# A change to a kernel

A Trainium2 kernel in Tile. Each change is traced through the code before it is run; then its result is given, and at the end why.

## The inputs

From the reference program:

~~~python
D_MODEL = 1024
BATCH = 1
SEQ = 256
DEPTH = 2
HEAD_DIM = 64
MEM_LEN = 256
MEM_HEADS = 4
MEM_WIDTH = MEM_HEADS * HEAD_DIM
MIX_WIDTH = D_MODEL
CONV_CH = MIX_WIDTH - MEM_WIDTH
CONV_WIDTH = 31
SWA_Q_HEADS = 12
SWA_KV_HEADS = 4
SWA_GROUP = SWA_Q_HEADS // SWA_KV_HEADS
SWA_Q_WIDTH = SWA_Q_HEADS * HEAD_DIM
SWA_KV_WIDTH = SWA_KV_HEADS * HEAD_DIM
WINDOW = 128
BLOCK = 128
D_FF_DENSE = 2816
N_EXPERTS = 8
TOP_K = 2
D_FF_EXPERT = 3584
N_EVEN = (DEPTH + 1) // 2
N_ODD = DEPTH // 2
RMS_EPS = 1e-6
LN_EPS = 1e-5
ALIBI_MAX_BIAS = 8.0
NEG_INF = -1e30
kernel_name = "hybrid_conformer_swa_alibi_mem_moe"
_drawn_inputs = setup_inputs
def setup_inputs(seed: int = 0) -> dict:
    key = jax.random.key(seed)
    ks = iter(jax.random.split(key, 40))
    f32 = jnp.float32
    def nrm(shape, scale):
        return jax.random.normal(next(ks), shape, f32) * scale
    def gain(shape):
        return 1.0 + 0.05 * jax.random.normal(next(ks), shape, f32)
    D = D_MODEL
    return {
        "x": nrm((BATCH, SEQ, D), 1.0),
        "mem": nrm((BATCH, MEM_LEN, D), 1.0),
        "mem_norm_g": gain((D,)),
        "w_mem_kv": nrm((D, 2 * MEM_WIDTH), D ** -0.5),
        "mem_k_norm_g": gain((HEAD_DIM,)),
        "cv_attn_norm_g": gain((N_EVEN, D)),
        "cv_w_in": nrm((N_EVEN, D, 2 * CONV_CH + MEM_WIDTH), D ** -0.5),
        "cv_b_glu": nrm((N_EVEN, 2 * CONV_CH), 0.02),
        "cv_dw_w": nrm((N_EVEN, CONV_WIDTH, CONV_CH), CONV_WIDTH ** -0.5),
        "cv_dw_b": nrm((N_EVEN, CONV_CH), 0.02),
        "cv_ln_g": gain((N_EVEN, CONV_CH)),
        "cv_ln_b": nrm((N_EVEN, CONV_CH), 0.02),
        "cv_memq_norm_g": gain((N_EVEN, HEAD_DIM)),
        "cv_w_out": nrm((N_EVEN, MIX_WIDTH, D), MIX_WIDTH ** -0.5),
        "cv_ffn_norm_g": gain((N_EVEN, D)),
        "cv_w_gate": nrm((N_EVEN, D, D_FF_DENSE), D ** -0.5),
        "cv_w_up": nrm((N_EVEN, D, D_FF_DENSE), D ** -0.5),
        "cv_w_down": nrm((N_EVEN, D_FF_DENSE, D), D_FF_DENSE ** -0.5),
        "sw_attn_norm_g": gain((N_ODD, D)),
        "sw_w_in": nrm((N_ODD, D, SWA_Q_WIDTH + 2 * SWA_KV_WIDTH + MEM_WIDTH), D ** -0.5),
        "sw_q_norm_g": gain((N_ODD, HEAD_DIM)),
        "sw_k_norm_g": gain((N_ODD, HEAD_DIM)),
        "sw_sinks": nrm((N_ODD, SWA_Q_HEADS), 0.5),
        "sw_memq_norm_g": gain((N_ODD, HEAD_DIM)),
        "sw_w_out": nrm((N_ODD, MIX_WIDTH, D), MIX_WIDTH ** -0.5),
        "sw_ffn_norm_g": gain((N_ODD, D)),
        "sw_router": nrm((N_ODD, D, N_EXPERTS), D ** -0.5),
        "sw_we_gate": nrm((N_ODD, N_EXPERTS, D, D_FF_EXPERT), D ** -0.5),
        "sw_we_up": nrm((N_ODD, N_EXPERTS, D, D_FF_EXPERT), D ** -0.5),
        "sw_we_down": nrm((N_ODD, N_EXPERTS, D_FF_EXPERT, D), D_FF_EXPERT ** -0.5),
    }
def setup_inputs(seed=0):
    import zlib
    import numpy as np
    out = dict(_drawn_inputs(seed))
    spreads = {}
    factors = {'mem_norm_g': 4.867,
     'mem_k_norm_g': 8.0,
     'cv_memq_norm_g': 8.0,
     'sw_q_norm_g': 3.713,
     'sw_k_norm_g': 4.366,
     'sw_memq_norm_g': 8.0,
     'sw_sinks': 64.0}
    for name, (base, spread) in spreads.items():
        noise = np.random.default_rng([zlib.crc32(name.encode()), seed]).standard_normal(out[name].shape)
        drawn = base * np.exp(spread * noise) if base else spread * noise
        out[name] = __import__('jax').numpy.asarray(drawn.astype(out[name].dtype))
    for name, factor in factors.items():
        out[name] = (out[name] * factor).astype(out[name].dtype)
    return out
~~~

## The kernel

This version passes the check below. Parts that the changes do not touch are left out, as marked.

~~~python
from contextlib import ExitStack
import concourse.bass as bass
import concourse.tile as tile
from concourse import mybir
from concourse._compat import with_exitstack
F32 = mybir.dt.float32
F32R = mybir.dt.float32r
BF16 = mybir.dt.bfloat16
I32 = mybir.dt.int32
U32 = mybir.dt.uint32
AF = mybir.ActivationFunctionType
OP = mybir.AluOpType
AX = mybir.AxisListType
PSUM = bass.MemoryType.PSUM
P = 128
S = 256
D = 1024
KD = D // P
CH = 768
NCT = CH // P
CW = 31
HD = 64
FF = 2816
NE = 8
FE = 3584
FC = 512
QH = 12
KVH = 4
RMS_EPS = 1e-6
LN_EPS = 1e-5
BIG = 1e30
RAW = 6
SPLIT = 4
# ... lines 34 to 36 left out
PIECES = 2
LOWPOOL = ((0, 1), (1, 0))
LN_FIRST = (0, 1)
LN_ORDER = (0, 1, 2, 3, 4, 5)
# ... lines 41 to 48 left out
):
    nc = tc.nc
    act, dve, pool, pe, sp = nc.scalar, nc.vector, nc.gpsimd, nc.tensor, nc.sync
    consts = ctx.enter_context(tc.tile_pool(name="consts", bufs=1))
    raw = ctx.enter_context(tc.tile_pool(name="raw", bufs=RAW))
    split = ctx.enter_context(tc.tile_pool(name="split", bufs=SPLIT))
    sm = ctx.enter_context(tc.tile_pool(name="sm", bufs=4))
    xp = ctx.enter_context(tc.tile_pool(name="xp", bufs=2))
    turns = ["raw"]
    def raw_tile():
        tag = turns[0]
        turns.append(turns.pop(0))
        return dict(raw=raw, whi=split, wlo=split).get(tag, xp).tile([P, 2048], F32, name="raw", tag=tag,
                                                          bufs=dict(raw=RAW, xn=1, whi=SPLIT, wlo=SPLIT).get(tag))
    def load_rows(src, nk):
        t = raw_tile()
        v = t.rearrange("p (k n) -> p k n", k=nk)
        sp.dma_start(v, src.rearrange("(k p) n -> p k n", p=P))
        return v
    def halves(v, low=None, pieces=PIECES, after=None):
        k, n = v.shape[1], v.shape[2]
        hi = split.tile([P, 2048], F32R, name="whi", tag="whi").rearrange("p (k n) -> p k n", k=k)
        lo = split.tile([P, 2048], F32R, name="wlo", tag="wlo").rearrange("p (k n) -> p k n", k=k)
        step = k // pieces
        with ExitStack() as pins:
            for ins in after or ():
                pins.enter_context(tc.issue_after(ins))
            for i in range(0, k, step):
                act.copy(hi[:, i:i + step], v[:, i:i + step])
                (low or dve).tensor_tensor(lo[:, i:i + step], v[:, i:i + step], hi[:, i:i + step].bitcast(F32),
                                           op=OP.subtract)
        return hi, lo
    def mm3(ps, a, b, first, last):
        ah, al = a
        bh, bl = b
        pe.matmul(ps, ah, bh, start=first, stop=False)
        pe.matmul(ps, al, bh, start=False, stop=False)
        pe.matmul(ps, ah, bl, start=False, stop=last)
# ... lines 87 to 89 left out
    ident = consts.tile([P, P], F32, name="ident")
    pool.memset(ident, 0.0)
    pool.affine_select(ident, ident, pattern=[[-1, P]], compare_op=OP.not_equal, fill=1.0, base=0,
                       channel_multiplier=1)
    neghalf = consts.tile([P, 16], F32, name="neghalf")
    pool.memset(neghalf, -0.5)
    ones = consts.tile([P, P], F32, name="ones")
    pool.memset(ones, 1.0)
    offs = {}
    def param_rows(tile_, items, r0, todo):
        first = r0
        for name, src, n in items:
# ... lines 102 to 112 left out
    n0 = param_rows(rows0, (("cvg", cv_attn_norm_g, D), ("bglu", cv_b_glu, 2 * CH)), 0, first)
    for dst, src in first:
        sp.dma_start(dst, src)
    cols = consts.tile([P, P], F32, name="cols")
    def col(name, k=0):
        return cols[:, offs[name] + k:offs[name] + k + 1]
# ... lines 119 to 122 left out
    def powneghalf(ss, n, eps):
        ms = sm.tile([P, 16], F32, name="ms", tag="ms")
        r = sm.tile([P, 16], F32, name="rs", tag="rs")
        pool.tensor_scalar(ms[:, :n], ss, eps, None, op0=OP.add)
        pool.tensor_tensor(r[:, :n], ms[:, :n], neghalf[:, :n], op=OP.pow)
        return r
    def first_sum(ssum, t, src, junk):
        act.activation(junk, src, AF.Square, accum_out=ssum[:, t, 0:1])
        pool.tensor_scalar(ssum[:, t, 1:2], ssum[:, t, 0:1], D * RMS_EPS, None, op0=OP.add)
    def token_rstd(ssum, t, src, junk):
        dve.tensor_tensor_reduce(junk, src, src, 1.0, ssum[:, t, 1:2], op0=OP.mult, op1=OP.add,
                                 accum_out=ssum[:, t, 2:3])
        r = sm.tile([P, 1], F32, name="rt", tag="rt")
        pool.tensor_tensor(r, ssum[:, t, 2:3], neghalf[:, 0:1], op=OP.pow)
        return r
    with ExitStack() as ph:
        big = ph.enter_context(tc.tile_pool(name="big", bufs=1, reuse_waits="tile"))
        wk = ph.enter_context(tc.tile_pool(name="wk", bufs=2, reuse_waits="tile"))
        psb = ph.enter_context(tc.tile_pool(name="psb", bufs=2, space=PSUM))
        psx = []
        def bank(tag, name):
            if tag in ("mm", "tp"):
                return psb.tile([P, 512], F32, name=name, tag=tag)
            return psx[-1].tile([P, 512], F32, name=name, tag=tag,
                                bufs=dict(sc=2, cv=1, o=1, acc=4, so=1)[tag])
        def phase(name):
# ... lines 149 to 151 left out
            psx.append(pstack.enter_context(tc.tile_pool(name=name, bufs=1, space=PSUM, reuse_waits="tile")))
        pstack = ph.enter_context(ExitStack())
        def new_sums():
            return sm.tile([P, 2, 3], F32, name="ssum", tag="ssum")
        def junk_tile():
            return wk.tile([P, 512], BF16, name="junk", tag="hsq")
        def pair_tile(name):
            hi = xp.tile([P, KD, S], F32R, name=name + "h", tag="xh")
            lo = xp.tile([P, KD, S], F32R, name=name + "l", tag="xl")
            return hi, lo
        last = []
        def normed_T(src, rs, g, dst=None):
            xn = dst or xp.tile([P, 2, D], F32, name="xn", tag="xn", bufs=1)
            for t in range(2):
                for n in range(2):
                    dve.tensor_scalar_mul(xn[:, t, n * 512:(n + 1) * 512], src[:, t, n * 512:(n + 1) * 512],
                                          rs[t][:, 0:1])
            hi, lo = pair_tile("x")
            for kk in range(KD // 2):
                b = bank("tp", "xt").rearrange("p (a n) -> p a n", a=2)
                for t in range(2):
                    for a in range(2):
                        pe.transpose(b[:, a, t * P:(t + 1) * P], xn[:, t, (2 * kk + a) * P:(2 * kk + a + 1) * P],
                                     ident)
                for a in range(2):
                    k = 2 * kk + a
                    e0 = act.activation(hi[:, k, :], b[:, a, :], AF.Identity, scale=col(g, k))
                    e1 = dve.scalar_tensor_tensor(lo[:, k, :], b[:, a, :], col(g, k), hi[:, k, :].bitcast(F32),
                                                  op0=OP.mult, op1=OP.subtract)
            last[:] = [e0.ins, e1.ins]
            return hi, lo
        def norm_heads(ps3, nh, dsts):
            sq = wk.tile([P, 512], F32, name="hsq", tag="hsq").rearrange("p (n d) -> p n d", d=HD)[:, :nh, :]
            act.activation(sq, ps3, AF.Square)
            ss = sm.tile([P, 16], F32, name="hss", tag="hss")
            dve.reduce_sum(ss[:, :nh], sq, axis=AX.X)
            r = powneghalf(ss[:, :nh], nh, HD * RMS_EPS)
            for i0, cnt, dst in dsts:
                dve.tensor_tensor(dst, ps3[:, i0:i0 + cnt, :],
                                  r[:, i0:i0 + cnt, None].to_broadcast([P, cnt, HD]), op=OP.mult)
        def heads_T(src, npair, g, dst, t):
            b = bank("tp", "ht")
            for q in range(npair):
                pe.transpose(b[:, q * P:(q + 1) * P], src[:, q * P:(q + 1) * P], ident)
            act.activation(dst[:, 0:npair, t * P:(t + 1) * P],
                           b[:, :npair * P].rearrange("p (q n) -> p q n", q=npair), AF.Identity, scale=col(g))
# ... lines 198 to 206 stand in the diff
                s = big1.tile([P, 2, S + 1], F32, name="s", tag="s", bufs=2)
# ... lines 208 to 229 stand in the diff
                    o = (t * 2 + par) * P
# ... lines 231 to 251 stand in the diff
            if n == 0:
                first_sum(ssum, t, hs, junk_tile())
            else:
                return token_rstd(ssum, t, hs, junk_tile())
        def project_out(unit, cT, order):
            ssum = new_sums()
            for n in range(2):
                acc = [bank("mm", f"wo{t}") for t in range(2)]
                w = []
                for i, t in ((0, 0), (0, 1), (1, 0), (1, 1)) if n == 0 else ((0, 0), (1, 0), (0, 1), (1, 1)):
                    if len(w) == i:
                        w.append(unit(n, i))
                    for j in range(4):
                        mm3(acc[t], [c[:, order[4 * i + j], t * P:(t + 1) * P] for c in cT],
                            [c[:, j, :] for c in w[i]], i == 0 and j == 0, i == 1 and j == 3)
                rs = [add_residual(acc[t], t, n, ssum) for t in range(2)]
            return rs
        phase("ps0")
        l0 = ExitStack()
        big0 = l0.enter_context(tc.tile_pool(name="big0", bufs=1, reuse_waits="tile"))
        wk0 = l0.enter_context(tc.tile_pool(name="wk0", bufs=2, reuse_waits="tile"))
        dram = l0.enter_context(tc.tile_pool(name="ud", bufs=1, space=bass.MemoryType.DRAM))
        sum0 = new_sums()
        for t in range(2):
            first_sum(sum0, t, h[:, t, 0:512], junk_tile())
        rs0 = [token_rstd(sum0, t, h[:, t, 512:], junk_tile()) for t in range(2)]
        pc = bank("tp", "pc")
# ... lines 279 to 281 left out
        x0 = normed_T(h, rs0, "cvg")
        PAD = CW - 1
        GT = 8
        UW = PAD + S + 6
        u = big0.tile([P, NCT, UW], F32, name="u")
        pool.memset(u[:, :, :PAD], 0.0)
        pool.memset(u[:, :, PAD + S:], 0.0)
        ud = dram.tile([NCT, P, UW], F32, name="ud")
        eye4 = consts.tile([P, 32], F32, name="eye4")
        pool.tensor_tensor(eye4, ident[:, 0:32], ident[:, 32:64], op=OP.add)
        for q in range(2, 4):
            pool.tensor_tensor(eye4, eye4, ident[:, 32 * q:32 * (q + 1)], op=OP.add)
        pick = big0.tile([P, 2], F32, name="pick")
        pool.memset(pick, 0.0)
        for q in range(4):
            pool.memset(pick[q * 32:q * 32 + 1, q // 2:q // 2 + 1], 1.0)
        w4 = big0.tile([P, GT, 4 * NCT], F32, name="w4")
        cv = big0.tile([P, NCT, S], F32, name="cv")
        rows1 = consts.tile([P, P], F32, name="rows1")
        n1 = n0
        win = [load_rows(cv_w_in[0][:, 0:256], KD), load_rows(cv_w_in[0][:, CH:CH + 256], KD)]
        taps = [cv[:96, 0, i * P:(i + 1) * P] for i in range(2)]
        pool.memset(taps[1], 0.0)
        small = []
        for q in range(GT):
            nj = min(4, CW - 4 * q)
            small.append((taps[q // 4][(q % 4) * 24:(q % 4 + 1) * 24, :nj * 32].rearrange("r (j n) -> r j n", n=32),
                          cv_dw_w[0][4 * q:4 * q + nj, :].rearrange("j (r n) -> r j n", n=32)))
        n1 = param_rows(rows1, (("memg", mem_norm_g, D), ("dwb", cv_dw_b, CH), ("lng", cv_ln_g, CH),
                                ("lnb", cv_ln_b, CH), ("hmk", mem_k_norm_g, HD), ("hmq0", cv_memq_norm_g, HD),
                                ("ffg", cv_ffn_norm_g, D), ("swg", sw_attn_norm_g, D),
                                ("hsq", sw_q_norm_g, HD), ("hsk", sw_k_norm_g, HD),
                                ("hmq1", sw_memq_norm_g, HD)), n0, small)
        for i in range(1, 3):
            for o in (0, CH):
                for dst, src in small[:5]:
                    sp.dma_start(dst, src)
                del small[:5]
                win.append(load_rows(cv_w_in[0][:, o + i * 256:o + (i + 1) * 256], KD))
# ... lines 321 to 380 stand in the diff
                    k == 0, k == KD - 1)
# ... lines 382 to 446 stand in the diff
            if i == 0:
                sp.dma_start(t[:, 0:2, :], w[:, 6:8, :])
                sp.dma_start(t[:, 2:4, :], w[:, 0:2, :])
# ... lines 450 to 456 stand in the diff
        phase("psf")
        acc = [[bank("acc", f"ff{t}{n}") for n in range(2)] for t in range(2)]
        NB = FF // 256
        def ff_down(i, hid):
            w = halves(load_rows(cv_w_down[0][i * 256:(i + 1) * 256, :], 2))
            for t in range(2):
                for n in range(2):
                    for j in range(2):
                        mm3(acc[t][n], [m[:, j, t * P:(t + 1) * P] for m in hid],
                            [m[:, j, n * 512:(n + 1) * 512] for m in w],
                            i == 0 and j == 0, i == NB - 1 and j == 1)
        prev = None
        for i in range(NB):
            wg = halves(load_rows(cv_w_gate[0][:, i * 256:(i + 1) * 256], KD), after=last if i == 1 else None)
            wu = halves(load_rows(cv_w_up[0][:, i * 256:(i + 1) * 256], KD), after=last if i == 1 else None)
            hh = wkf.tile([P, 2, S], F32R, name="hh", tag="hh")
            hl = wkf.tile([P, 2, S], F32R, name="hl", tag="hl")
            for j in range(2):
                pg, pu = bank("mm", "fg")[:, :S], bank("mm", "fu")[:, :S]
                for ps, w in ((pg, wg), (pu, wu)):
                    for k in range(KD):
                        mm3(ps, [m[:, k, j * P:(j + 1) * P] for m in w], [m[:, k, :] for m in xf],
                            k == 0, k == KD - 1)
                sg = wkf.tile([P, S], F32, name="fsg", tag="sg")
                act.activation(sg, pg, AF.Silu)
                hx = wkf.tile([P, S], F32, name="hx", tag="hx")
# ... lines 483 to 493 left out
        c1 = pair_tile("d")
        big1 = ph.enter_context(tc.tile_pool(name="big1", bufs=1, reuse_waits="tile"))
        dist = big1.tile([P, S], F32, name="dist")
        pool.iota(dist, pattern=[[-1, S]], base=P, channel_multiplier=1, allow_small_or_imprecise_dtypes=True)
        pool.affine_select(dist, dist, pattern=[[-1, S]], compare_op=OP.is_ge, fill=BIG, base=P,
                           channel_multiplier=1)
        pool.affine_select(dist, dist, pattern=[[1, S]], compare_op=OP.is_ge, fill=BIG, base=-1,
                           channel_multiplier=-1)
        kTs = big1.tile([P, 2, S], F32, name="kTs")
        vs_ = big1.tile([P, 2, 256], F32, name="vsw")
        q1T = big1.tile([P, 6, S], F32, name="q1T")
        mq1T = big1.tile([P, 2, S], F32, name="mq1T")
# ... lines 506 to 508 left out
                :, j0:j0 + cnt, par, :]
        for blk in (2, 1, 0):
            w = [halves(load_rows(sw_w_in[0][i * 512:(i + 1) * 512, blk * 512:(blk + 1) * 512], 4),
                        after=last if blk == 1 else None) for i in range(2)]
            pin = [bank("sc" if blk == 1 else "mm", "pin") for t in range(2)]
            for i in range(2):
                for t in range(2):
                    for k in range(4 * i, 4 * i + 4):
                        mm3(pin[t], [m[:, k, t * P:(t + 1) * P] for m in x1], [m[:, k % 4, :] for m in w[i]],
                            k == 0, k == KD - 1)
            for t in range(2):
                ps = pin[t]
                p3 = ps.rearrange("p (n d) -> p n d", d=HD)
                if blk == 2:
                    act.copy(vs_[:, t, :], ps[:, :256])
                    qn = wk.tile([P, 256], F32, name="qn", tag="kn")
                    norm_heads(p3[:, 4:8, :], 4, [(0, 4, qn.rearrange("p (n d) -> p n d", d=HD))])
                    heads_T(qn, 2, "hmq1", mq1T, t)
                elif blk == 1:
                    kn = wk.tile([P, 256], F32, name="kn", tag="kn")
                    norm_heads(p3, 8, [(0, 1, qdst(t, 1, 0, 2, 1)), (1, 3, qdst(t, 1, 1, 0, 3)),
                                       (4, 4, kn.rearrange("p (n d) -> p n d", d=HD))])
                    heads_T(kn, 2, "hsk", kTs, t)
                else:
                    norm_heads(p3, 8, [(0, 3, qdst(t, 0, 0, 0, 3)), (3, 3, qdst(t, 0, 1, 0, 3)),
                                       (6, 2, qdst(t, 1, 0, 0, 2))])
                    heads_T(qn1[t][:, :384], 3, "hsq", q1T[:, 0:3, :], t)
# ... lines 536 to 542 stand in the diff
                b = bank("so", "so").rearrange("p (q n) -> p q n", n=P)
# ... lines 544 to 553 stand in the diff
            t = raw_tile().rearrange("p (k n) -> p k n", k=4)
            w = sw_w_out[0][:, n * 512:(n + 1) * 512]
            def part(j0, kp, i0, cnt):
                for par in range(2):
                    b0 = (6 * kp + 3 * par + i0) * HD
                    sp.dma_start(t[par * HD:(par + 1) * HD, j0:j0 + cnt, :],
                                 w[b0:b0 + cnt * HD, :].rearrange("(k p) n -> p k n", p=HD))
            if i == 0:
                sp.dma_start(t[:, 0:2, :], w[CH:, :].rearrange("(k p) n -> p k n", p=P))
                part(2, 0, 0, 2)
            else:
                part(0, 0, 2, 1)
                part(1, 1, 0, 3)
            return halves(t)
        rs2 = project_out(unit1, c1, wo_order)
    with ExitStack() as ph:
        one = ph.enter_context(tc.tile_pool(name="one", bufs=1, reuse_waits="tile"))
        ga = ExitStack()
        wk = ga.enter_context(tc.tile_pool(name="mwk", bufs=2, reuse_waits="tile"))
        rts = ExitStack()
        rt = rts.enter_context(tc.tile_pool(name="rt", bufs=1, reuse_waits="tile"))
        prt = rts.enter_context(tc.tile_pool(name="prt", bufs=4, space=PSUM, reuse_waits="tile"))
        bank = None
        def bank(name):
            return prt.tile([P, 512], F32, name=name, tag="t")
        gain = rt.tile([P, D], F32, name="gain")
        sp.dma_start(gain, bass.AP(tensor=sw_ffn_norm_g.tensor, offset=sw_ffn_norm_g.offset, ap=[[0, P], [1, D]]))
# ... lines 581 to 628 left out
        before = one.tile([P, NE, NE], F32, name="before")
        pool.memset(before, 1.0)
        pool.affine_select(before, before, pattern=[[1, NE], [-1, NE]], compare_op=OP.is_ge, fill=0.0, base=-1,
                           channel_multiplier=0)
# ... lines 633 to 647 left out
        for kk in range(KD // 2):
# ... lines 649 to 654 left out
            for k in range(2 * kk, 2 * kk + 2):
                q = k % 4
                pe.matmul(plt[q * 32:(q + 1) * 32, :], router[:, k, :], xT[:, k, :], start=(k < 4), stop=(k >= 4),
                          tile_position=(0, q * 32))
# ... lines 659 to 702 left out
        pfix = psm.enter_context(tc.tile_pool(name="pfix", bufs=1, space=PSUM, reuse_waits="tile"))
        pt = psm.enter_context(tc.tile_pool(name="pt", bufs=3, space=PSUM, reuse_waits="tile"))
        mwk = ga.enter_context(tc.tile_pool(name="mwk2", bufs=1, reuse_waits="tile"))
        def bank(name):
            return pt.tile([P, 512], F32, name=name, tag="t")
        def fixed(name):
            return pfix.tile([P, 512], F32, name=name)
        pa, pb, po = fixed("pa"), fixed("pb"), fixed("po")
        py = [fixed(f"py{n}") for n in range(2)]
# ... lines 712 to 731 left out
        def permuted(dst, src):
            n = src.shape[1]
            pr = one.tile([P, 2, NE, NE], F32, name="pr", tag="pr")
# ... lines 735 to 737 left out
        def turns_of():
            pr = one.tile([P, 2, NE, NE], F32, name="pr", tag="pr")[:, 0]
# ... lines 740 to 831 left out
        def down(p, hT, w):
            for q in range(BLK):
                o = q * P if q < 4 else (q - 4) * P + HD
                for n in range(2):
                    pe.matmul(py[n][n * HD:(n + 1) * HD, :], hT[:, o:o + HD], w[q // 2][:, q % 2, n * 512:(n + 1) * 512],
                              start=(p == 0 and q == 0), stop=(p == NR - 1 and q == BLK - 1),
                              tile_position=(0, n * HD))
# ... lines 839 to 873 left out
        with tc.manual_schedule(engines={mybir.EngineType.PE}):
# ... lines 875 to 914 left out
        wk = ph.enter_context(tc.tile_pool(name="owk", bufs=1, reuse_waits="tile"))
        pgu = ph.enter_context(tc.tile_pool(name="pgu", bufs=4, space=PSUM, reuse_waits="tile"))
        py = ph.enter_context(tc.tile_pool(name="py", bufs=2, space=PSUM, reuse_waits="tile"))
        pt = ph.enter_context(tc.tile_pool(name="ot", bufs=2, space=PSUM, reuse_waits="tile"))
        def bank(name):
            return pt.tile([P, 512], F32, name=name, tag="t")
# ... lines 921 to 987 left out
def kernel(**inputs):
# ... lines 989 to 995 left out
    for name in _INS:
        a = _np.ascontiguousarray(inputs[name])
        arrays[f"in_{name}_dram"] = a
        args.append(nc.dram_tensor(f"in_{name}_dram", a.shape, _mybir.dt.from_np(a.dtype), kind="ExternalInput").ap())
    for i, (shape, dtype) in enumerate(_OUTS):
        dt = _mybir.dt.from_np(_np.dtype(dtype))
        args.append(nc.dram_tensor(f"out_{i}_dram", shape, dt, kind="ExternalOutput").ap())
# ... lines 1003 to 1006 left out
~~~

## The check

Each version is built for the chip and then run in the instruction-level simulator with its race detector on. The run must end, and the outputs must be finite and agree with the reference within bounds. A version can fail by a data race, a semaphore race, a deadlock, NaN or inf, wrong values, a read of memory that it has not written, or a refusal by the build. The simulator fills memory that was never written with NaN and refuses most reads of bytes that still belong to an earlier tile. Tile gives a tile its slot at its first write; tiles of one tag take their slots in the order in which the code first writes them, while other ready work may be reordered; a deadlock over slots is found when the kernel is built. The race detector takes semaphore waits and drains, with what follows from them, as order. Queue order serves between TensorE's matmuls and transposes, except in the row-tile case below; on another engine it does not order a compute instruction's write after an earlier compute instruction's read, whatever the distance. It also counts as data races, when nothing orders them, two engines on one PSUM bank and 32-partition quadrant, reads included; two matmuls from different row tiles of one tiling mode into one bank and quadrant; and two Pool instructions in which different Q7 cores both read or both write the same 16 partitions, the cores being counted from each operand's start partition. A wait on an engine's compute instruction covers its earlier compute instructions. Most reads of SBUF or PSUM bytes last written under another tensor's name are refused, padding included.

## Change 1, to the kernel above

~~~diff
--- before.py
+++ after.py
@@ -198,9 +198,10 @@
         big1 = None
         def attend(qT, kT, v, nt, dst, slopes=None, sink=None):
             nk = nt * P
-            sc = [bank("sc", f"sc{par}") for par in range(2)]
+            b = bank("sc", "sc").rearrange("p (a n) -> p a n", a=2)
+            sc = [b[:, par, :nk] for par in range(2)]
             for par in range(2):
-                pe.matmul(sc[par][:, :nk], qT(par), kT(par), start=True, stop=True)
+                pe.matmul(sc[par], qT(par), kT(par), start=True, stop=True)
             ne = nk
             nm = sm.tile([P, 2], F32, name="nm", tag="nm")
             if slopes is not None:
@@ -208,22 +209,22 @@
                 ne = nk + 1
                 pool.tensor_copy(s[:, :, nk:nk + 1], sink[:, :, None])
                 for par in range(2):
-                    dve.scalar_tensor_tensor(s[:, par, :nk], dist[:, S - nk:], -slopes[par], sc[par][:, :nk],
+                    dve.scalar_tensor_tensor(s[:, par, :nk], dist[:, S - nk:], -slopes[par], sc[par],
                                              op0=OP.mult, op1=OP.add)
-                sc = [s[:, 0, :], s[:, 1, :]]
+                sc = [s[:, 0, :ne], s[:, 1, :ne]]
                 dve.tensor_reduce(nm, s[:, :, :ne], axis=AX.X, op=OP.max, negate=True)
             else:
-                for par in range(2):
-                    dve.tensor_reduce(nm[:, par:par + 1], sc[par][:, :ne], axis=AX.X, op=OP.max, negate=True)
+                dve.tensor_reduce(nm, b[:, :, :nk], axis=AX.X, op=OP.max, negate=True)
             den = sm.tile([P, 2], F32, name="den", tag="den")
             pr = wk.tile([P, 2, S + 1], F32, name="pr", tag="pr")
             for par in range(2):
-                act.activation(pr[:, par, :ne], sc[par][:, :ne], AF.Exp, bias=nm[:, par:par + 1],
+                act.activation(pr[:, par, :ne], sc[par], AF.Exp, bias=nm[:, par:par + 1],
                                accum_out=den[:, par:par + 1])
             rden = sm.tile([P, 2], F32, name="rden", tag="rden")
             dve.reciprocal(rden, den)
             for par in range(2):
                 dve.tensor_scalar_mul(pr[:, par, :nk], pr[:, par, :nk], rden[:, par:par + 1])
+            yield
             b = bank("tp", "pt")
             for t in range(nt):
                 for par in range(2):
@@ -231,21 +232,25 @@
                     pe.transpose(b[:, o:o + P], pr[:, par, t * P:(t + 1) * P], ident)
             pT = wk.tile([P, 512], F32, name="pT", tag="pT")
             act.copy(pT[:, :nt * 2 * P], b[:, :nt * 2 * P])
+            yield
             for par in range(2):
                 for t in range(nt):
                     o = (t * 2 + par) * P
                     pe.matmul(dst[par * HD:(par + 1) * HD, :], v(par, t), pT[:, o:o + P],
                               start=(t == 0), stop=(t == nt - 1))
+            yield
         def evac_pair(hi, lo, ps, low=None):
             act.copy(hi, ps)
             (low or dve).tensor_tensor(lo, ps, hi.bitcast(F32), op=OP.subtract)
-        def mem_attend(qT, cT, n):
-            b = bank("o", "mo").rearrange("p (q n) -> p q n", n=P)
-            for q in range(2):
-                attend(lambda par: qT[par * HD:(par + 1) * HD, q, n * P:(n + 1) * P],
-                       lambda par: mkT[par * HD:(par + 1) * HD, q, :],
-                       lambda par, t: mv[:, t, (2 * q + par) * HD:(2 * q + par + 1) * HD], 2, b[:, q, :])
-            evac_pair(cT[0][:, 6:8, n * P:(n + 1) * P], cT[1][:, 6:8, n * P:(n + 1) * P], b[:, 0:2, :])
+        def mem_attend(qT, cT, n, b):
+            b = b.rearrange("p (q n) -> p q n", n=P)
+            pairs = [attend(lambda par, q=q: qT[par * HD:(par + 1) * HD, q, n * P:(n + 1) * P],
+                            lambda par, q=q: mkT[par * HD:(par + 1) * HD, q, :],
+                            lambda par, t, q=q: mv[:, t, (2 * q + par) * HD:(2 * q + par + 1) * HD], 2, b[:, q, :])
+                     for q in range(2)]
+            def done():
+                evac_pair(cT[0][:, 6:8, n * P:(n + 1) * P], cT[1][:, 6:8, n * P:(n + 1) * P], b[:, 0:2, :])
+            return pairs, done
         def add_residual(ps, t, n, ssum):
             hs = h[:, t, n * 512:(n + 1) * 512]
             dve.tensor_tensor(hs, ps, hs, op=OP.add)
@@ -321,60 +326,111 @@
         assert not small
         memx = raw_tile().rearrange("p (t d) -> p t d", t=2)
         sp.dma_start(memx, mem[0].rearrange("(t p) d -> p t d", p=P))
-        for i in range(3):
-            wa, wg = [halves(m, pool if (i, j) in LOWPOOL else None, after=None)
-                      for j, m in enumerate(win[2 * i:2 * i + 2])]
-            for j in range(2):
-                c = 2 * i + j
-                pa, pg = bank("mm", "pa")[:, :S], bank("sc", "pg")[:, :S]
-                for ps, w in ((pa, wa), (pg, wg)):
-                    for k in range(KD):
-                        mm3(ps, [m[:, k, j * P:(j + 1) * P] for m in w], [m[:, k, :] for m in x0],
-                            k == 0, k == KD - 1)
-                sg = wk0.tile([P, S], F32, name="sg", tag="sg")
-                act.activation(sg, pg, AF.Sigmoid, bias=col("bglu", NCT + c))
-                dve.scalar_tensor_tensor(u[:, c, PAD:PAD + S], pa, col("bglu", c), sg, op0=OP.add, op1=OP.mult)
-                act.dma_start(ud[c], u[:, c, :])
-        pw = bank("tp", "pw")
-        for q in range(2):
-            pe.transpose(pw[:, q * 96:(q + 1) * 96], taps[q], ident[:96, :96])
-        dve.tensor_copy(w4.rearrange("p g r -> p (g r)"), pw[:, :192])
-        pc = bank("tp", "pc")
-        pe.transpose(pc[:, :n1 - n0], rows1[:n1 - n0, :], ident[:n1 - n0, :n1 - n0])
-        dve.tensor_copy(cols[:, n0:n1], pc[:, :n1 - n0])
-        for name, n, f in (("memg", KD, 32.0), ("ffg", KD, 32.0), ("swg", KD, 32.0),
-                           ("hmk", 1, 8.0), ("hsk", 1, 8.0)):
-            c = cols[:, offs[name]:offs[name] + n]
-            dve.tensor_scalar_mul(c, c, f)
         sinks = consts.tile([P, QH], F32, name="sinks")
-        sp.dma_start(sinks, bass.AP(tensor=sw_sinks.tensor, offset=sw_sinks.offset, ap=[[0, P], [1, QH]]))
         router0 = consts.tile([P, KD, NE], F32, name="router0")
-        sp.dma_start(router0, sw_router[0].rearrange("(k p) e -> p k e", p=P))
-        summ = new_sums()
-        for t in range(2):
-            first_sum(summ, t, memx[:, t, 0:512], junk_tile())
-        rsm = [token_rstd(summ, t, memx[:, t, 512:], junk_tile()) for t in range(2)]
-        mT = normed_T(memx, rsm, "memg", memx)
+        shelf = xp.tile([P, 2048], F32, name="bands", tag="xn", bufs=1)
+        T = shelf[:, :1024].rearrange("p (g q n) -> p g q n", g=GT, q=4)
+        mean = shelf[:, 1024:1024 + S]
+        csq = [shelf[:, 1280 + i * S:1280 + (i + 1) * S] for i in range(2)]
         mkT = big.tile([P, 2, S], F32, name="mkT")
         mv = big.tile([P, 2, 256], F32, name="mv")
-        wkv = [halves(load_rows(w_mem_kv[i * 512:(i + 1) * 512, :], 4)) for i in range(2)]
-        pkv = [bank("mm", "pkv") for t in range(2)]
-        for i in range(2):
+        c0 = pair_tile("c")
+        q0T = big0.tile([P, 2, S], F32, name="mqT")
+        halfs = {}
+        shifted = {}
+        def glu(c):
+            i, j = c // 2, c % 2
+            if j == 0:
+                halfs["glu"] = [halves(m, pool if (i, q) in LOWPOOL else None)
+                                for q, m in enumerate(win[2 * i:2 * i + 2])]
+            pa, pg = bank("mm", "pa")[:, :S], bank("sc", "pg")[:, :S]
+            for ps, w in zip((pa, pg), halfs["glu"]):
+                for k in range(KD):
+                    mm3(ps, [m[:, k, j * P:(j + 1) * P] for m in w], [m[:, k, :] for m in x0],
+                        k == 0, k == KD - 1)
+            sg = wk0.tile([P, S], F32, name="sg", tag="sg")
+            act.activation(sg, pg, AF.Sigmoid, bias=col("bglu", NCT + c))
+            dve.scalar_tensor_tensor(u[:, c, PAD:PAD + S], pa, col("bglu", c), sg, op0=OP.add, op1=OP.mult)
+            act.dma_start(ud[c], u[:, c, :])
+        def shift(c):
+            shifted[c] = wk0.tile([P, 4, UW - 4], F32, name="sh", tag="sh", bufs=1)
+            for q in range(4):
+                act.dma_start(shifted[c][:, q, :], bass.AP(tensor=ud.tensor, offset=ud[c, 32 * q, 0:1].offset,
+                                                           ap=[[1, 4], [UW, 32], [1, UW - 4]]))
+        def small_params():
+            pw = bank("tp", "pw")
+            for q in range(2):
+                pe.transpose(pw[:, q * 96:(q + 1) * 96], taps[q], ident[:96, :96])
+            dve.tensor_copy(w4.rearrange("p g r -> p (g r)"), pw[:, :192])
+            pc = bank("tp", "pc")
+            pe.transpose(pc[:, :n1 - n0], rows1[:n1 - n0, :], ident[:n1 - n0, :n1 - n0])
+            dve.tensor_copy(cols[:, n0:n1], pc[:, :n1 - n0])
+            for name, n, f in (("memg", KD, 32.0), ("ffg", KD, 32.0), ("swg", KD, 32.0),
+                               ("hmk", 1, 8.0), ("hsk", 1, 8.0)):
+                cc = cols[:, offs[name]:offs[name] + n]
+                dve.tensor_scalar_mul(cc, cc, f)
+        def conv(c):
+            pool.tensor_tensor(T, eye4[:, None, None, :].to_broadcast([P, GT, 4, 32]),
+                               w4[:, :, 4 * c:4 * c + 4, None].to_broadcast([P, GT, 4, 32]), op=OP.mult)
+            sh = shifted[c]
+            pcv = bank("cv", "pcv")[:, :S]
+            for g in range(GT):
+                for q in range(4):
+                    pe.matmul(pcv[q * 32:(q + 1) * 32, :], T[:, g, q, :], sh[:, q, 4 * g:4 * g + S],
+                              start=(g == 0), stop=(g == GT - 1), tile_position=(0, q * 32))
+            act.activation(cv[:, c, :], pcv, AF.Identity, bias=col("dwb", c))
+        def conv_mean():
+            pm = bank("tp", "pmean")[:, :S]
+            for i, c in enumerate(LN_FIRST):
+                pe.matmul(pm, ones, cv[:, c, :], start=(i == 0), stop=(i == len(LN_FIRST) - 1))
+            act.mul(mean, pm, 1.0 / (len(LN_FIRST) * P))
+        def conv_sums(i):
+            c = LN_ORDER[i]
+            dve.tensor_tensor(cv[:, c, :], cv[:, c, :], mean, op=OP.subtract)
+            sq = csq[i % 2]
+            act.activation(sq, cv[:, c, :], AF.Square)
+            for q, src in ((i % 2, cv[:, c, :]), (2 + i % 2, sq)):
+                pe.matmul(pst[q * 32:(q + 1) * 32, :], ones[:, 0:32], src, start=(i < 2), stop=(i >= NCT - 2),
+                          tile_position=(0, q * 32))
+        def conv_rstd():
+            st = wk0.tile([P, S], F32, name="st", tag="sg")
+            act.copy(st, pst)
+            pcl = bank("tp", "pcl")
             for t in range(2):
-                for k in range(4 * i, 4 * i + 4):
-                    mm3(pkv[t], [m[:, k, t * P:(t + 1) * P] for m in mT], [m[:, k % 4, :] for m in wkv[i]],
-                        k == 0, k == KD - 1)
-        for t in range(2):
-            ps = pkv[t]
+                pe.matmul(pcl[:, 2 * t:2 * t + 2], st[:, t * P:(t + 1) * P], pick, start=True, stop=True)
+            pcl = pcl[:, 0:4].rearrange("p (t q) -> p q t", q=2)
+            mr = sm.tile([P, 2], F32, name="mr", tag="mr")
+            dve.tensor_scalar_mul(mr, pcl[:, 0, :], 1.0 / CH)
+            m2 = sm.tile([P, 2], F32, name="m2", tag="m2")
+            dve.tensor_tensor(m2, mr, mr, op=OP.mult)
+            vs = sm.tile([P, 2], F32, name="vs", tag="vs")
+            dve.scalar_tensor_tensor(vs, pcl[:, 1, :], 1.0 / CH, m2, op0=OP.mult, op1=OP.subtract)
+            rv = powneghalf(vs, 2, LN_EPS)
+            dve.tensor_tensor(mr, mr, rv[:, :2], op=OP.mult)
+            return mr, rv
+        def conv_spread(mr, rv):
+            pbc = bank("cv", "pbc")
+            for i, v in enumerate((rv, mr)):
+                for t in range(2):
+                    pe.matmul(pbc[:, i * S + t * P:i * S + (t + 1) * P], v[:, t:t + 1].to_broadcast([P, P]), ident,
+                              start=True, stop=True)
+            for c in range(NCT):
+                y = cv[:, c, :]
+                dve.tensor_tensor(y, y, pbc[:, :S], op=OP.mult)
+                dve.tensor_tensor(y, y, pbc[:, S:], op=OP.subtract)
+                act.activation(y, y, AF.Silu, scale=col("lng", c), bias=col("lnb", c))
+                evac_pair(c0[0][:, c, :], c0[1][:, c, :], y, pool)
+        def mem_kv(mT, wkv, t):
+            ps = bank("mm", "pkv")
+            for k in range(KD):
+                mm3(ps, [m[:, k, t * P:(t + 1) * P] for m in mT], [m[:, k % 4, :] for m in wkv[k // 4]],
+                    k == 0, k == KD - 1)
             act.copy(mv[:, t, :], ps[:, 256:])
             kn = wk.tile([P, 256], F32, name="kn", tag="kn")
             norm_heads(ps[:, :256].rearrange("p (n d) -> p n d", d=HD), 4,
                        [(0, 4, kn.rearrange("p (n d) -> p n d", d=HD))])
-            heads_T(kn, 2, "hmk", mkT, t)
-        c0 = pair_tile("c")
-        wq = halves(load_rows(cv_w_in[0][:, 2 * CH:], KD))
-        q0T = big0.tile([P, 2, S], F32, name="mqT")
-        for t in range(2):
+            return kn
+        def mem_q(wq, t):
             ps = bank("mm", "pmq")
             for k in range(KD):
                 mm3(ps[:, :256], [m[:, k, t * P:(t + 1) * P] for m in x0], [m[:, k, :] for m in wq],
@@ -382,65 +438,7 @@
             qn = wk.tile([P, 256], F32, name="qn", tag="kn")
             norm_heads(ps[:, :256].rearrange("p (n d) -> p n d", d=HD), 4,
                        [(0, 4, qn.rearrange("p (n d) -> p n d", d=HD))])
-            heads_T(qn, 2, "hmq0", q0T, t)
-        for n in range(2):
-            mem_attend(q0T, c0, n)
-        bands = xp.tile([P, 2, GT, 4, 32], F32, name="bands", tag="xn", bufs=1)
-        for c in range(NCT):
-            T = bands[:, c % 2]
-            pool.tensor_tensor(T, eye4[:, None, None, :].to_broadcast([P, GT, 4, 32]),
-                               w4[:, :, 4 * c:4 * c + 4, None].to_broadcast([P, GT, 4, 32]), op=OP.mult)
-            sh = [wk0.tile([P, UW - 4], F32, name="sh", tag="sh", bufs=6) for _ in range(4)]
-            for q in range(4):
-                act.dma_start(sh[q], bass.AP(tensor=ud.tensor, offset=ud[c, 32 * q, 0:1].offset,
-                                                  ap=[[1, 4], [UW, 32], [1, UW - 4]]))
-            pcv = bank("cv", "pcv")[:, :S]
-            for g in range(GT):
-                for q in range(4):
-                    pe.matmul(pcv[q * 32:(q + 1) * 32, :], T[:, g, q, :], sh[q][:, 4 * g:4 * g + S],
-                              start=(g == 0), stop=(g == GT - 1), tile_position=(0, q * 32))
-            act.activation(cv[:, c, :], pcv, AF.Identity, bias=col("dwb", c))
-        pm = bank("sc", "pmean")[:, :S]
-        for i, c in enumerate(LN_FIRST):
-            pe.matmul(pm, ones, cv[:, c, :], start=(i == 0), stop=(i == len(LN_FIRST) - 1))
-        mean = wk0.tile([P, S], F32, name="mean", tag="sg")
-        act.mul(mean, pm, 1.0 / (len(LN_FIRST) * P))
-        pst = bank("sc", "pst")[:, :S]
-        for i, c in enumerate(LN_ORDER):
-            dve.tensor_tensor(cv[:, c, :], cv[:, c, :], mean, op=OP.subtract)
-            sq = wk0.tile([P, S], F32, name="csq", tag="sg")
-            act.activation(sq, cv[:, c, :], AF.Square)
-            for q, src in ((i % 2, cv[:, c, :]), (2 + i % 2, sq)):
-                pe.matmul(pst[q * 32:(q + 1) * 32, :], ones[:, 0:32], src, start=(i < 2), stop=(i >= NCT - 2),
-                          tile_position=(0, q * 32))
-        st = wk0.tile([P, S], F32, name="st", tag="sg")
-        act.copy(st, pst)
-        pcl = bank("o", "pcl")
-        for t in range(2):
-            pe.matmul(pcl[:, 2 * t:2 * t + 2], st[:, t * P:(t + 1) * P], pick, start=True, stop=True)
-        pcl = pcl[:, 0:4].rearrange("p (t q) -> p q t", q=2)
-        mr = sm.tile([P, 2], F32, name="mr", tag="mr")
-        dve.tensor_scalar_mul(mr, pcl[:, 0, :], 1.0 / CH)
-        m2 = sm.tile([P, 2], F32, name="m2", tag="m2")
-        dve.tensor_tensor(m2, mr, mr, op=OP.mult)
-        vs = sm.tile([P, 2], F32, name="vs", tag="vs")
-        dve.scalar_tensor_tensor(vs, pcl[:, 1, :], 1.0 / CH, m2, op0=OP.mult, op1=OP.subtract)
-        rv = powneghalf(vs, 2, LN_EPS)
-        dve.tensor_tensor(mr, mr, rv[:, :2], op=OP.mult)
-        pbc = bank("o", "pbc")
-        for t in range(2):
-            pe.matmul(pbc[:, t * P:(t + 1) * P], rv[:, t:t + 1].to_broadcast([P, P]), ident, start=True, stop=True)
-        for t in range(2):
-            pe.matmul(pbc[:, S + t * P:S + (t + 1) * P], mr[:, t:t + 1].to_broadcast([P, P]), ident,
-                      start=True, stop=True)
-        for c in range(NCT):
-            y = cv[:, c, :]
-            dve.tensor_tensor(y, y, pbc[:, :S], op=OP.mult)
-            dve.tensor_tensor(y, y, pbc[:, S:], op=OP.subtract)
-            act.activation(y, y, AF.Silu, scale=col("lng", c), bias=col("lnb", c))
-            evac_pair(c0[0][:, c, :], c0[1][:, c, :], y, pool)
-        l0.close()
-        wo_order = (6, 7, 0, 1, 2, 3, 4, 5)
+            return qn
         def unit0(n, i):
             t = raw_tile().rearrange("p (k n) -> p k n", k=4)
             w = cv_w_out[0][:, n * 512:(n + 1) * 512].rearrange("(k p) n -> p k n", p=P)
@@ -450,7 +448,97 @@
             else:
                 sp.dma_start(t, w[:, 2:6, :])
             return halves(t)
-        rsf = project_out(unit0, c0, wo_order)
+        with tc.manual_schedule(engines={mybir.EngineType.PE}):
+            pst = bank("o", "pst")[:, :S]
+            glu(0)
+            glu(1)
+            small_params()
+            sp.dma_start(sinks, bass.AP(tensor=sw_sinks.tensor, offset=sw_sinks.offset, ap=[[0, P], [1, QH]]))
+            sp.dma_start(router0, sw_router[0].rearrange("(k p) e -> p k e", p=P))
+            shift(0)
+            glu(2)
+            conv(0)
+            shift(1)
+            glu(3)
+            conv(1)
+            shift(2)
+            glu(4)
+            conv_mean()
+            conv(2)
+            shift(3)
+            conv_sums(0)
+            glu(5)
+            conv_sums(1)
+            conv(3)
+            shift(4)
+            summ = new_sums()
+            for t in range(2):
+                first_sum(summ, t, memx[:, t, 0:512], junk_tile())
+            rsm = [token_rstd(summ, t, memx[:, t, 512:], junk_tile()) for t in range(2)]
+            mT = normed_T(memx, rsm, "memg", memx)
+            conv_sums(2)
+            wkv = [halves(load_rows(w_mem_kv[i * 512:(i + 1) * 512, :], 4)) for i in range(2)]
+            kn0 = mem_kv(mT, wkv, 0)
+            conv(4)
+            shift(5)
+            conv_sums(3)
+            kn1 = mem_kv(mT, wkv, 1)
+            wq = halves(load_rows(cv_w_in[0][:, 2 * CH:], KD))
+            conv_sums(4)
+            conv(5)
+            heads_T(kn0, 2, "hmk", mkT, 0)
+            qn0 = mem_q(wq, 0)
+            heads_T(kn1, 2, "hmk", mkT, 1)
+            conv_sums(5)
+            qn1_ = mem_q(wq, 1)
+            heads_T(qn0, 2, "hmq0", q0T, 0)
+            mr, rv = conv_rstd()
+            b = bank("mm", "mo")
+            mo0 = mem_attend(q0T, c0, 0, b[:, :256])
+            a0, a1 = mo0[0]
+            next(a0)
+            heads_T(qn1_, 2, "hmq0", q0T, 1)
+            next(a1)
+            conv_spread(mr, rv)
+            mo1 = mem_attend(q0T, c0, 1, b[:, 256:])
+            a2, a3 = mo1[0]
+            next(a0)
+            next(a2)
+            next(a1)
+            next(a0)
+            next(a3)
+            next(a1)
+            mo0[1]()
+            next(a2)
+            w = {(n, i): unit0(n, i) for i in range(2) for n in range(2)}
+            acc = {(n, t): bank(("mm", "sc")[n], f"wo{n}{t}") for n in range(2) for t in range(2)}
+            order = (6, 7, 0, 1, 2, 3, 4, 5)
+            def wo(j, n, t):
+                mm3(acc[n, t], [c[:, order[j], t * P:(t + 1) * P] for c in c0], [c[:, j % 4, :] for c in w[n, j // 4]],
+                    j == 0, j == KD - 1)
+            for j in range(2):
+                wo(j, 0, 0)
+            next(a3)
+            next(a2)
+            next(a3)
+            mo1[1]()
+            for j in range(2):
+                wo(j, 1, 0)
+            for j in range(2):
+                for n in range(2):
+                    wo(j, n, 1)
+            for j in range(2, 6):
+                for n in range(2):
+                    for t in range(2):
+                        wo(j, n, t)
+            ssum = new_sums()
+            for n in range(2):
+                for t in range(2):
+                    for j in range(6, 8):
+                        wo(j, n, t)
+                rsf = [add_residual(acc[n, t], t, n, ssum) for t in range(2)]
+        l0.close()
+        wo_order = (6, 7, 0, 1, 2, 3, 4, 5)
         xf = normed_T(h, rsf, "ffg")
         lf = ExitStack()
         wkf = lf.enter_context(tc.tile_pool(name="wkf", bufs=2, reuse_waits="tile"))
@@ -536,7 +624,11 @@
                     heads_T(qn1[t][:, 384:], 3, "hsq", q1T[:, 3:6, :], t)
             if blk == 1:
                 for n in range(2):
-                    mem_attend(mq1T, c1, n)
+                    pairs, done = mem_attend(mq1T, c1, n, bank("o", "mo"))
+                    for pair in pairs:
+                        for _ in pair:
+                            pass
+                    done()
         slope = [2.0 ** (-8.0 * (i + 1.0) / QH) for i in range(QH)]
         for n in range(2):
             for kp in range(2):
@@ -544,10 +636,12 @@
                 for j in range(3):
                     heads = [6 * kp + j, 6 * kp + 3 + j]
                     nt = n + 1
-                    attend(lambda par: q1T[par * HD:(par + 1) * HD, kp * 3 + j, n * P:(n + 1) * P],
-                           lambda par: kTs[par * HD:(par + 1) * HD, kp, :nt * P],
-                           lambda par, t: vs_[:, t, (2 * kp + par) * HD:(2 * kp + par + 1) * HD],
-                           nt, b[:, j, :], slopes=[slope[i] for i in heads], sink=sinks[:, heads[0]:heads[1] + 1:3])
+                    for _ in attend(lambda par: q1T[par * HD:(par + 1) * HD, kp * 3 + j, n * P:(n + 1) * P],
+                                    lambda par: kTs[par * HD:(par + 1) * HD, kp, :nt * P],
+                                    lambda par, t: vs_[:, t, (2 * kp + par) * HD:(2 * kp + par + 1) * HD],
+                                    nt, b[:, j, :], slopes=[slope[i] for i in heads],
+                                    sink=sinks[:, heads[0]:heads[1] + 1:3]):
+                        pass
                 evac_pair(c1[0][:, kp * 3:kp * 3 + 3, n * P:(n + 1) * P],
                           c1[1][:, kp * 3:kp * 3 + 3, n * P:(n + 1) * P], b[:, 0:3, :])
         def unit1(n, i):
~~~

### Trace

1. Hunks in order.
- `attend`: the two score tiles `sc0`, `sc1` (one bank each) become one tile `b` of tag `sc`, viewed as two 256-column halves. The no-slope path now does one reduction over both halves. Three `yield`s make it a generator.
- `mem_attend`: takes its output bank `b` as an argument and returns two generators and a `done` closure. The lambdas bind `q=q`.
- Layer 0: the straight code becomes functions. `shelf` (tag `xn`, 2048 floats) holds `T`, `mean` and `csq`. `sh` becomes one four-row tile with `bufs=1`. `pst` moves to tag `o`; `pmean` and `pcl` to `tp`; `pbc` to `cv`; the attention output to `mm`.
- `project_out` for layer 0 is replaced by `wo` calls inside a PE manual schedule, with accumulators on `mm` (n=0) and `sc` (n=1).
- Layer 1: both callers drain the generators at once, and `mem_attend` gets `bank("o", "mo")`.

2. Score bank. The new lines are `sc = [b[:, par, :nk] for par in range(2)]` and `pe.matmul(sc[par], qT(par), kT(par), start=True, stop=True)`. For memory attention nk = 256. The bank holds 512 fp32 columns: par 0 writes columns 0-255 and par 1 writes 256-511, both on partitions 0-127. The size fits.
The second `start=True` clears the bank's bits but leaves par 0's data alone. Par 0 has no later accumulating matmul, so the numbers are safe from the bit clearing.

3. Which rows of the array do the two matmuls use? `qT(par)` is `qT[par * HD:(par + 1) * HD, q, ...]` and `kT(par)` is `mkT[par * HD:(par + 1) * HD, q, :]`. With HD = 64, par 0 contracts over partitions 0-63 and par 1 over 64-127. The operands' start partition sets the row tile, so these are row tiles 0 and 64 of one mode (64 rows; 128 output partitions from 128 query columns). Both write all four quadrants of the same bank.
The Trainium skill's PSUM page says different row tiles may not access one bank at the same time, that the hardware does not arbitrate, and that software must synchronise them. Disjoint columns do not help, since a collision is by bank and quadrant.

4. Does anything order the pair? Between the two matmuls stands only the `for par` loop. No other engine reads or writes `b` between them, so par 1 needs no wait that covers par 0's completion. Both read `q0T` and `mkT`, which are already complete for par 0.
The PE manual schedule fixes issue order only, and PE queue order is exactly what does not serve across row tiles. Tile leaves two TensorE writes in one tile to queue order. The old code gave each par its own `bank("sc", f"sc{par}")`, two banks, and that separation is gone. The pair is unordered in the first `next(a0)` and in every later `attend`, including the window-attention calls with `kTs` (nt = 1: columns 0-127 and 256-383, same bank).

5. Other column-tiled matmuls: `pcv[q * 32:(q + 1) * 32, :]` and `pst[q * 32:(q + 1) * 32, :]` use `tile_position=(0, q * 32)`. All have row position 0 with full contraction and separate quadrants. The output matmuls `dst[par * HD:...]` contract over all 128 rows of `v` and differ only in column tile. None of these repeats the fault.

6. PE order and slots: could the build deadlock first?
- `mm`: two slots. `b` ("mo") takes one, `acc[0,0]` the other at the first `wo(j, 0, 0)`. `acc[0,1]` is first written after `mo1[1]()` evacuates `b`, and that evacuation depends only on earlier PE work.
- `sc`: a0, a1, a2, a3 each use one bank, freed by their reduction and Exp. `acc[1,0]` and `acc[1,1]` come later.
- `pr` (2): a0's is read by transposes in its second stage, before `next(a2)`; a1's before `next(a3)`. `pT` (2): a0 and a1 consume theirs in the third stage, before a2 and a3 reach stage two.
- `kn` (2): kn0 is transposed before `mem_q(wq, 0)`, kn1 before `mem_q(wq, 1)`.
- `sh` (1): each `shift(c+1)` follows `conv(c)`.
- `whi`/`wlo` (4): four `unit0` pairs fit after `wq` is read.
No cycle shows in the printed lines. What else `turns` holds is left out.

7. Are the moved reads initialised?
- `conv(0)` needs `w4` and `dwb`, both written by `small_params()` before it. That call also reads `taps`, which alias `cv[:96, 0]`, before `conv(0)` writes `cv[:, 0, :]`.
- `conv_mean` uses channels 0 and 1 after their convs. `conv_sums(i)` follows `conv(i)` for all six.
- `shelf` is 1024 + 256 + 512 = 1792 of 2048 columns. Each used piece is written before it is read.
- `c0` (tags `xh`/`xl`, two slots) is first written in `conv_spread`, after `x0`'s last read in `mem_q(wq, 1)`.

8. `mo` bank shared by n = 0 and 1: `mo0[1]()` reads columns 0-255 on ScalarE and VectorE while a2 and a3 write 256-511. Tile serialises different engines on one bank within a tensor, so this does not collide. Each (par, q, n) group runs its t = 0, 1 consecutively, so no open group loses its bits.

9. `pst` on `o`: quadrants 0 and 2 start at i = 0, 1 and 3 at i = 1, and all stop at i ≥ 4. They are separate zero regions. `pbc` takes `cv` after the last `pcv` is evacuated, and its four groups each finish in one matmul.

10. Weighing: the printed slots and initialisations close, and the reduction `b[:, :, :nk]` into `nm` [P, 2] is well shaped. The fault of steps 3 and 4 remains: in every `attend`, row tiles 0 and 64 write one bank and the same quadrants with nothing between them. It holds on every schedule and is first met at the first `next(a0)`. The forecast is a data race reported on the score bank.

Verdict before the run: it fails with a data race (chance of passing: 4 in 100).

### Result

The version failed with a data race.

~~~text
PsumBankConflict: PSUM bank conflict (core 0): PE WRITE(sc_1124) and the earlier PE WRITE(sc_1124) both use PSUM bank 5, partitions 0-31, and nothing orders them: the earlier instruction is PE instruction #635 and engine PE is only synchronized with PE instructions through #632. PSUM collision: two Tensor Engine matmuls from different row tiles (stationary operands at SBUF partitions 0 and 64, tiling mode 64x128) write the same PSUM bank quadrant (partitions 0-127 and 0-127) without ordering. The PE array runs different row tiles of one tiling mode concurrently; on trn2 this is NRT error 1004 (PSUM_COLLISION) at 4 or more fp32 columns per matmul and silently wrong sums at 1-2 columns.
Prior Instruction I-1125 :  PE Matmult wait:S[Activation_49]>=74 out=[dt.float32@sc_1124_set:[[512, 128], [1, 256]]] in=[dt.float32@mkT_222_set:[[512, 64], [1, 256]], dt.float32@mqT_226_set:[[512, 64], [1, 128]]] start_tensor_calc=True stop_tensor_calc=True tile_size=(64, 128) tile_position=(0, 0) 
Current Instruction I-1126 :  PE Matmult out=[dt.float32@sc_1124_set+256:[[512, 128], [1, 256]]] in=[dt.float32@mkT_222_set+32768:[[512, 64], [1, 256]], dt.float32@mqT_226_set+32768:[[512, 64], [1, 128]]] start_tensor_calc=True stop_tensor_calc=True tile_size=(64, 128) tile_position=(64, 0)  update:S[PE_49]+=2
~~~

## Trying a fix

Steps 3 and 4 found this fault. I-1125 (tile position (0, 0)) and I-1126 ((64, 0)) are the par 0 and par 1 score matmuls of `attend`, both writing `sc_1124`, PSUM bank 5. A repair must give each par its own bank again; `psb` and `ps0` already fill all eight, so a two-bank tile cannot fit while `sc` keeps its two slots.

~~~diff
--- before.py
+++ after.py
@@ -199,6 +199,5 @@
         def attend(qT, kT, v, nt, dst, slopes=None, sink=None):
             nk = nt * P
-            b = bank("sc", "sc").rearrange("p (a n) -> p a n", a=2)
-            sc = [b[:, par, :nk] for par in range(2)]
+            sc = [bank("sc", f"sc{par}")[:, :nk] for par in range(2)]
             for par in range(2):
                 pe.matmul(sc[par], qT(par), kT(par), start=True, stop=True)
@@ -215,5 +214,6 @@
                 dve.tensor_reduce(nm, s[:, :, :ne], axis=AX.X, op=OP.max, negate=True)
             else:
-                dve.tensor_reduce(nm, b[:, :, :nk], axis=AX.X, op=OP.max, negate=True)
+                for par in range(2):
+                    dve.tensor_reduce(nm[:, par:par + 1], sc[par], axis=AX.X, op=OP.max, negate=True)
             den = sm.tile([P, 2], F32, name="den", tag="den")
             pr = wk.tile([P, 2, S + 1], F32, name="pr", tag="pr")
~~~

The two row tiles now write different banks, and both callers of `attend` are covered. The new risk is slots: each generator takes both `sc` banks, so a1, a2 and a3 wait for the previous generator's Exp reads. Those need only earlier PE work and a `pr` slot, whose old transposes stand earlier in PE order; `acc[1, 0]` and `acc[1, 1]` come after all four. No cycle shows. A second fault in the rewritten layer 0 remains possible. Chance of passing: 83 in 100.

The patched version passed the check.

The run confirms the separate banks and meets no slot cycle or second fault in the rewritten layer 0; the patched version was not run on a chip. The patch cures the fault. It gives up the single reduction and the two-generator overlap of scores in `sc`. "A repair must give each par its own bank again" is too strong: a PE wait on par 0's completion before par 1 would also order the pair.

## Why change 1 failed

The deciding rule stands in the message and in the Trainium skill's PSUM page: different row tiles may not access one bank at once, and software must order them. Before the change, `bank("sc", f"sc{par}")` gave the two live score tiles different banks. A chip would meet this fault too: the skill page records error 1004 at 4 or more fp32 columns per matmul, and here there are 256 (not run on a chip).

The trace in hindsight. The forecast before the first run was right, and steps 3 and 4 decided it. Recounted: 1024 + 256 + 512 = 1792 columns of `shelf`, the two-slot orders of `pr`, `pT` and `kn`, and the quadrant starts of `pst` all hold. A deadlock over slots is found when the kernel is built, and the failing version was built and reached the run, so step 6's finding of no slot cycle is borne out. The patched version keeps the code of steps 7 to 9 and passed the whole check, so those findings met no objection there. With two score banks per generator the `sc` slots are tighter than step 6 counted, and they too closed. Step 6 left open what else `turns` holds, since those lines are left out.

To carry over. When a change packs two matmul outputs into one PSUM bank, compare the start partitions of their operands. If those starts put the matmuls in different row tiles of one tiling mode, as 0 and 64 do here, and both write the same quadrant of the bank, disjoint columns and queue order do not keep the writes apart. Separate banks, or a wait on the first matmul's completion, do.
